# A change to a kernel

A Trainium2 kernel in Tile. Each change is traced through the code before it is run; then its result is given, and at the end why.

## The inputs

From the reference program:

~~~python
D_MODEL = 1024
BATCH = 1
SEQ = 1024
DEPTH = 2
N_META = 16
HEAD_DIM = 64
A_Q_HEADS = D_MODEL // HEAD_DIM
A_KV_HEADS = A_Q_HEADS // 4
IDX_HEADS = 8
IDX_DIM = 64
B_HEADS = D_MODEL // HEAD_DIM
D_FF = 4 * D_MODEL
BLOCK = 128
TOPK_MAX = 256
ROPE_THETA = 10000.0
EPS = 1e-6
N_A = DEPTH // 2
N_B = DEPTH - N_A
A_Q_W = A_Q_HEADS * HEAD_DIM
A_KV_W = A_KV_HEADS * HEAD_DIM
IDX_Q_W = IDX_HEADS * IDX_DIM
A_SPLITS = (A_Q_W, A_Q_W + A_KV_W, A_Q_W + 2 * A_KV_W,
            A_Q_W + 2 * A_KV_W + IDX_Q_W, A_Q_W + 2 * A_KV_W + IDX_Q_W + IDX_DIM)
A_IN_W = A_SPLITS[-1] + IDX_HEADS
B_W = B_HEADS * HEAD_DIM
KV_IN_W = 2 * B_W + B_HEADS
kernel_name = "yoco_dsa_fox_hybrid"
_drawn_inputs = setup_inputs
def setup_inputs(seed: int = 0) -> dict:
    key = jax.random.key(seed)
    ks = jax.random.split(key, 18)
    def dense(k, shape, fan_in, scale=1.0):
        return jax.random.normal(k, shape, jnp.float32) * (scale * fan_in ** -0.5)
    def gain(k, shape):
        return 1.0 + 0.02 * jax.random.normal(k, shape, jnp.float32)
    kv_kv = dense(ks[11], (D_MODEL, 2 * B_W), D_MODEL)
    kv_f = dense(ks[17], (D_MODEL, B_HEADS), D_MODEL, 0.25)
    return {
        "x": jax.random.normal(ks[0], (BATCH, SEQ, D_MODEL), jnp.float32),
        "meta_tokens": jax.random.normal(ks[1], (N_META, D_MODEL), jnp.float32),
        "attn_norm": gain(ks[2], (DEPTH, D_MODEL)),
        "mlp_norm": gain(ks[3], (DEPTH, D_MODEL)),
        "mlp_w1": dense(ks[4], (DEPTH, D_MODEL, D_FF), D_MODEL),
        "mlp_w2": dense(ks[5], (DEPTH, D_FF, D_MODEL), D_FF),
        "a_w_in": dense(ks[6], (N_A, D_MODEL, A_IN_W), D_MODEL),
        "a_q_gain": gain(ks[7], (N_A, HEAD_DIM)),
        "a_k_gain": gain(ks[8], (N_A, HEAD_DIM)),
        "a_w_out": dense(ks[9], (N_A, A_Q_W, D_MODEL), A_Q_W),
        "kv_norm": gain(ks[10], (D_MODEL,)),
        "kv_w": jnp.concatenate([kv_kv, kv_f], axis=1),
        "kv_f_bias": jax.random.uniform(ks[12], (B_HEADS,), jnp.float32, 1.0, 4.0),
        "kv_k_gain": gain(ks[13], (HEAD_DIM,)),
        "b_w_q": dense(ks[14], (N_B, D_MODEL, B_W), D_MODEL),
        "b_q_gain": gain(ks[15], (N_B, HEAD_DIM)),
        "b_w_out": dense(ks[16], (N_B, B_W, D_MODEL), B_W),
    }
def setup_inputs(seed=0):
    import zlib
    import numpy as np
    out = dict(_drawn_inputs(seed))
    spreads = {}
    factors = {'attn_norm': 3.578,
     'a_q_gain': 8.0,
     'a_k_gain': 8.0,
     'kv_norm': 8.0,
     'kv_k_gain': 8.0,
     'b_q_gain': 8.0}
    for name, (base, spread) in spreads.items():
        noise = np.random.default_rng([zlib.crc32(name.encode()), seed]).standard_normal(out[name].shape)
        drawn = base * np.exp(spread * noise) if base else spread * noise
        out[name] = __import__('jax').numpy.asarray(drawn.astype(out[name].dtype))
    for name, factor in factors.items():
        out[name] = (out[name] * factor).astype(out[name].dtype)
    return out
~~~

## The kernel

This version passes the check below. Parts that the changes do not touch are left out, as marked.

~~~python
import math
from contextlib import ExitStack
from itertools import islice
import concourse.bass as bass
import concourse.tile as tile
from concourse import mybir
from concourse.masks import make_identity
from concourse._compat import with_exitstack
F32 = mybir.dt.float32
F32R = mybir.dt.float32r
I32 = mybir.dt.int32
AF = mybir.ActivationFunctionType
OP = mybir.AluOpType
PSUM = bass.MemoryType.PSUM
P = 128
D = 1024
NK = D // P
SEQ = 1024
NMETA = 16
T = SEQ + NMETA
NB = SEQ // P
NW = NB + 1
HD = 64
AH = 16
AG = 4
IH = 8
FF = 4096
TOPK = 256
EPS = 1e-6
NEG = -1.0e30
FAR = -3.0e38
QW, KW = 1024, 256
CH_A = ((0, 348), (348, 346), (694, 346))
CH_Q = ((NMETA, 342), (NMETA + 342, 342), (NMETA + 684, 340))
# ... lines 35 to 40 stand in the diff
ROPE_POOL = tuple(f"q{i}" for i in range(8)) + ("k0", "k1")
WHOLE_B = 4
LAGB = (6, 3)
FILLS = (7, 8, 7, 8)
BPB = (1, 1, 1, 1, 1, 1, 2, 2)
L = [NMETA + P * (b + 1) for b in range(NB)]
SC_OFF = {}
_o = 0
for _b in range(1, NB):
    SC_OFF[_b] = _o
    _o += L[_b]
SC_W = _o
SPARE = NK * T - SC_W
WIN = [(0, NMETA)] + [(NMETA + P * b, P) for b in range(NB)]
VWIN = [(P * b, P) for b in range(NB)] + [(SEQ, NMETA)]
# ... lines 56 to 64 left out
    return cs + [(K0, L[b] - K0)] if b > 3 else cs
def chunks_of(n):
    parts = -(-n // 400)
    size = -(-n // parts)
    size += size % 2
    out, s = [], 0
    while s < n:
        out.append((s, min(size, n - s)))
        s += size
    return out
@with_exitstack
def trunk(ctx: ExitStack, tc: tile.TileContext, x, meta_tokens, attn_norm, mlp_norm, mlp_w1, mlp_w2,
          a_w_in, a_q_gain, a_k_gain, a_w_out, kv_norm, kv_w, kv_f_bias, kv_k_gain,
          b_w_q, b_q_gain, b_w_out, rope_cos, rope_sin, out):
    nc = tc.nc
# ... lines 80 to 92 stand in the diff
    sel = cst.tile([P, P], F32, name="sel")
    nc.vector.memset(sel, 0.0)
    nc.vector.memset(sel[0:HD, 0:HD], -0.5 / HD)
    nc.vector.memset(sel[HD:P, HD:P], -0.5 / HD)
    sel2 = cst.tile([P, 2], F32, name="sel2")
    nc.vector.memset(sel2, 0.0)
# ... lines 99 to 105 stand in the diff
    G_AQ, G_AK, G_BK, G_BQ = (gains[:, i:i + 1] for i in range(4))
    ng = cst.tile([P, 4, NK], F32, name="ng")
    def copy(dst, src, scale=1.0):
        nc.scalar.activation(dst, src, AF.Copy, scale=scale)
    def f32(ap):
        return ap.bitcast(F32)
    def split(hi, lo, src, pool=False):
        copy(hi, src)
        (nc.gpsimd if pool else nc.vector).tensor_tensor(lo, src, f32(hi), OP.subtract)
    n_w = [0]
    def w_tiles():
        n_w[0] += 1
        i = n_w[0]
        return (wp.tile([P, NK, P], F32, tag="wr", name=f"wr{i}"), wp.tile([P, NK, P], F32R, tag="wh", name=f"wh{i}"),
                wp.tile([P, NK, P], F32R, tag="wl", name=f"wl{i}"))
    def weights(w, c0, n, r0=0, gain=None, pool=False):
        raw, wh, wl = w_tiles()
        nc.sync.dma_start(raw[:, :, 0:n], w[r0:r0 + D, c0:c0 + n].rearrange("(k p) m -> p k m", p=P))
        if gain is not None:
            nc.gpsimd.tensor_tensor(raw[:, :, 0:n], raw[:, :, 0:n],
                                    gain.rearrange("p (k o) -> p k o", o=1).to_broadcast([P, NK, n]), OP.mult)
        split(wh[:, :, 0:n], wl[:, :, 0:n], raw[:, :, 0:n], pool)
        return wh, wl
    def wide_weights(w, c0, gain=None):
        out_ = []
        for half in range(2):
            raw, wh, wl = (t.rearrange("p k m -> p (k m)").rearrange("p (k m) -> p k m", k=NK // 2) for t in w_tiles())
            nc.sync.dma_start(raw, w[half * 512:half * 512 + 512, c0:c0 + 256].rearrange("(k p) m -> p k m", p=P))
            if gain is not None:
                g = gain[:, 4 * half:4 * half + 4]
                nc.gpsimd.tensor_tensor(raw, raw, g.rearrange("p (k o) -> p k o", o=1).to_broadcast([P, NK // 2, 256]),
                                        OP.mult)
            split(wh, wl, raw)
            out_.append((wh, wl))
        return out_
    def gemm(w, c0, n, xh, xl, chunks, evac, r0=0, gain=None, pool=False):
        wh, wl = weights(w, c0, n, r0, gain, pool)
        outs = [bank("pt" if n_w[0] % 2 else "ps") for _ in chunks]
        for k in range(NK):
            for j, (a, b) in enumerate(((wh, xh), (wh, xl), (wl, xh))):
                for o, (s, m) in zip(outs, chunks):
                    nc.tensor.matmul(o[0:n, 0:m], a[:, k, 0:n], b[:, k, s:s + m],
                                     start=(k == 0 and j == 0), stop=(k == NK - 1 and j == 2))
            if k == NK - 1:
                evac([(o, s, m) for o, (s, m) in zip(outs, chunks)])
            yield
    def gemm_c(w, c0, n, xh, xl, chunks, evac, gain=None, pool=False, fine=False):
        wh, wl = weights(w, c0, n, 0, gain, pool)
        post = None
        for s, m in chunks:
            o = bank()
            for k in range(NK):
                for j, (a, b) in enumerate(((wh, xh), (wh, xl), (wl, xh))):
                    nc.tensor.matmul(o[0:n, 0:m], a[:, k, 0:n], b[:, k, s:s + m],
                                     start=(k == 0 and j == 0), stop=(k == NK - 1 and j == 2))
                if fine and k in (2, 5):
                    if post is not None:
                        post()
                        post = None
                    yield
            if post is not None:
                post()
            post = evac(o, s, m)
            yield
        if post is not None:
            post()
    def gemm_v(w, c0, xh, xl, evac, gain=None):
        ws = wide_weights(w, c0, gain)
        for t, (t0, n) in enumerate(VWIN):
            o = bank()
            for half, (wh, wl) in enumerate(ws):
# ... lines 177 to 183 left out
    def weave(*gs):
        live = [[g[0], g[1], 0, g[2] if len(g) > 2 else 1.0] for g in gs]
# ... lines 186 to 190 left out
    def run(g):
        for _ in g:
            pass
    def pump(g, n):
        for _ in range(n):
            if next(g, "end") == "end":
                return False
        return True
    def chain(*gs):
        for g in gs:
            yield from g
    def newton(y, v, y2):
        nc.vector.scalar_tensor_tensor(y2, v, -0.5 * EPS, y2, OP.add, OP.mult)
        nc.vector.scalar_tensor_tensor(y, y2, 1.5, y, OP.add, OP.mult)
    def rsqrt_small(v, y, y2):
        nc.scalar.activation(y2, v, AF.Ln)
        nc.scalar.activation(y, y2, AF.Exp, scale=-0.5)
# ... lines 208 to 212 left out
    HWID = SQW
    def head_norm(hp, o, s, m, gain, dst, sqt, nb, ee=None):
        n_hn[0] += 1
        i = n_hn[0]
        src = o[:, 0:m]
        sq = sqt[:, 0:m]
        nc.scalar.activation(sq, src, AF.Square)
        return lambda: head_norm_rest(hp, i, src, sq, s, m, gain, dst, nb, ee)
    def head_norm_rest(hp, i, src, sq, s, m, gain, dst, nb, ee):
        ss = bank("pt" if ee is None else "ps")
        nc.tensor.matmul(ss[:, 0:m], sel, sq, start=True, stop=True)
        v = ss[:, 0:m]
        ln = hp.tile([P, HWID], F32, tag="ln", name=f"ln{i}", bufs=1)[:, 0:m]
# ... lines 226 to 232 left out
        nc.scalar.activation(y, ln, AF.Exp, scale=-0.5)
# ... lines 234 to 241 left out
    FULL = [P, NK, T]
    s3 = big.tile([P, IH, T], F32R, tag="A", name="qis")
    scb = big.tile(FULL, F32, tag="B", name="sc")
# ... lines 245 to 253 left out
    att_in = tc.alloc_tile_pool(name="att_in", bufs=1, reuse_waits="tile")
# ... lines 255 to 261 left out
    xp = tc.alloc_tile_pool(name="xp", bufs=1, reuse_waits="tile")
    xh = xp.tile(FULL, F32R, name="xh")
    xl = xp.tile(FULL, F32R, name="xl")
# ... lines 265 to 269 left out
    def prenorm():
        for t, (t0, n) in enumerate(WIN):
            xt = vaf[:, t % 4 * D:t % 4 * D + D]
# ... lines 273 to 275 left out
            ss, v, y, y2 = (x_st[0:n, t, i:i + 1] for i in range(4))
# ... lines 277 to 283 left out
            for c in range(2):
                pt = bank("pt").rearrange("p (j q) -> p j q", j=4)
# ... lines 286 to 291 left out
    with tc.tile_pool(name="inw", bufs=2, reuse_waits="tile") as iw:
        rc = iw.tile([P, T], F32, name="rc", bufs=1)
        rs = iw.tile([P, T], F32, name="rs", bufs=1)
        def rope(src, dst, rows, name, s, m):
            rot = iw.tile([P, HWID], F32, tag="rot", name=f"rot{name}_{s}", bufs=3)[0:rows, 0:m]
            src, c, sn = src[0:rows, 0:m], rc[0:rows, s:s + m], rs[0:rows, s:s + m]
# ... lines 298 to 338 left out
            def evac(o, s, m):
                raw = raw_tile(f"qi{mi}", s)
                copy(raw[:, 0:m], o[:, 0:m])
                rope(raw, raw[:, 0:m], P, f"qi{mi}", s, m)
                e, o = s3[:, 2 * mi, s:s + m], s3[:, 2 * mi + 1, s:s + m]
                r0, r1 = raw[0:HD, 0:m], raw[HD:P, 0:m]
                copy(e[0:HD], r0)
                copy(o[HD:P], r1)
                nc.vector.tensor_tensor(e[HD:P], r0, f32(e[0:HD]), OP.subtract)
                nc.vector.tensor_tensor(o[0:HD], r1, f32(o[HD:P]), OP.subtract)
            return evac
        def k_evac(mi):
            def evac(o, s, m):
                raw = raw_tile(f"k{mi}", s)
                rest = head_norm(iw, o, s, m, G_AK, raw[:, 0:m], sqa[:, s:], 1)
                def post():
                    rest()
                    rope(raw, ka[:, mi, s:s + m], P, f"k{mi}", s, m)
                return post
# ... lines 358 to 362 left out
            def evac(o, s, m):
                raw = raw_tile(f"q{mi}", s)
                nc.scalar.activation(sqa[:, s:s + m], o[:, 0:m], AF.Square)
                copy(raw[:, 0:m], o[:, 0:m], G_AQ)
                if mi == 0 and s == 0:
                    qas.append(big.tile(FULL, F32, tag="A", name="qa"))
                rope(raw, qas[0][:, mi, s:s + m], P, f"q{mi}", s, m)
                if not ends(s):
                    return None
                def post():
                    for t, (t0, n) in enumerate(WIN):
                        nc.tensor.matmul(rqb[0][:, t * AH + 2 * mi:t * AH + 2 * mi + 2], sqa[:, t0:t0 + P], sel2,
                                         start=True, stop=True)
                return post
# ... lines 377 to 455 left out
        def a_gemm(c0, n, evac, chunks=CH_A, fine=False, pool=True):
# ... lines 457 to 482 left out
        qa = qas[0]
# ... lines 484 to 494 left out
    with tc.tile_pool(name="atw", bufs=2, reuse_waits="tile") as aw:
# ... lines 496 to 500 left out
        qs_ = [aw.tile([P, AH, P], F32R, name=f"qs{i}", bufs=1) for i in range(2)]
# ... lines 502 to 518 left out
        def pv_out(po, g, t0, n, name):
            pov = po[:, 0:4 * n].rearrange("p (i e q) -> p i e q", i=2, e=2)
            for c0, e in ((0, 0), (HD, 1)):
                dst = qa[c0:c0 + HD, 2 * g:2 * g + 2, t0:t0 + n]
                copy(dst, pov[HD - c0:P - c0, :, e])
                nc.vector.tensor_tensor(dst, dst, pov[c0:c0 + HD, :, e], OP.add)
        def meta_block():
            qs = q_stack(0, qsm)
            o = bank()
            M = NMETA
# ... lines 529 to 535 left out
            st = aw.tile([M, 2, AH], F32, name="stm", bufs=1)
# ... lines 537 to 548 left out
            pt = bank()
# ... lines 550 to 554 left out
            for g in range(AG):
                po = bank()
# ... lines 557 to 566 left out
        def unit(b, g, qs, pr):
            n = L[b]
            bias = bias0 if b == 0 else scs(b)
# ... lines 570 to 573 left out
            for j in range(4):
# ... lines 575 to 577 left out
                for ci, (s, m) in enumerate(cs):
# ... lines 579 to 582 left out
                    dst = nm[:, 0, j:j + 1] if ci == len(cs) - 1 else mx[:, j, ci:ci + 1]
# ... lines 584 to 586 left out
                if j % 2:
                    pair = slice(j - 1, j + 1)
                    nc.vector.tensor_tensor(nm[:, 1, pair], nm[:, 0, pair], sn8[:, w + j - 1:w + j + 1], OP.mult)
                    for i in (j - 1, j):
                        nc.scalar.activation(pr[i][:, 0:n], pr[i][:, 0:n], AF.Exp, bias=nm[:, 1, i:i + 1],
                                             scale=sp8[:, w + i:w + i + 1], accum_out=nm[:, 2, i:i + 1])
                    nc.vector.reciprocal(nm[:, 3, pair], nm[:, 2, pair])
                    for i in (j - 1, j):
                        nc.gpsimd.tensor_scalar(pr[i][:, 0:n], pr[i][:, 0:n], nm[:, 3, i:i + 1], 0.0, OP.mult, OP.add)
                    yield
# ... lines 597 to 601 left out
        def pv_stream(units):
            steps = [(b, g, pr, kb) for b, g, pr in units for kb in range(b + 2)]
            ths = {}
            def front(i):
# ... lines 606 to 608 left out
                rows, q0 = (NMETA, Q0) if rest else (P, 0)
                n = P - q0
                pt = bank("pt")
                for j in range(4):
                    nc.tensor.transpose(pt[0:rows, j * n:j * n + n], pr[j][q0:P, c0:c0 + rows], ident[q0:P, q0:P])
                full = whole(b, i)
                th = aw.tile([P, 2, 512], F32 if full else F32R, tag="th", name=f"th{i}", bufs=3)
                if full:
                    copy(th[0:rows, 0, 0:4 * n], pt[0:rows, 0:4 * n])
                else:
                    split(th[0:rows, 0, 0:4 * n], th[0:rows, 1, 0:4 * n], pt[0:rows, 0:4 * n])
# ... lines 620 to 622 left out
            for i, (b, g, pr, kb) in enumerate(steps):
                if i + LOOK < len(steps):
                    front(i + LOOK)
                if kb == 0:
                    po = bank("po")
                th, rows, n = ths.pop(i)
                first, last = kb == 0, kb == b + 1
                dst = po.rearrange("p (j q) -> p j q", j=4)[:, :, P - n:]
                src = th[0:rows, :, 0:4 * n].rearrange("p v (j q) -> p v j q", j=4)
                if whole(b, i):
                    nc.tensor.matmul(dst, f32(va[0:rows, kb, g, :]), src[:, 0], start=first, stop=last)
                else:
                    for v in range(2):
                        nc.tensor.matmul(dst, va[0:rows, kb, g, :], src[:, v], start=(first and v == 0),
                                         stop=(last and v == 1))
                if kb == b + 1:
                    pv_out(po, g, NMETA + P * b, P, f"{b}_{g}")
                yield
        meta = meta_block()
        units = [(b, g, []) for b in range(NB) for g in range(AG)]
        pvs = pv_stream(units)
        qs = {0: q_stack(NMETA, qs_[0])}
        for u, (b, g, pr) in enumerate(units):
            if g == 1 and b + 1 < NB:
                qs[b + 1] = q_stack(NMETA + P * (b + 1), qs_[(b + 1) % 2])
            todo = [(unit(b, g, qs[b], pr), 4 * len(key_chunks(b)) + 2)]
            if u >= LAG:
                n = units[u - LAG][0] + 2
                todo.append((islice(pvs, n), n))
            if b < 5:
                n = min(THR_A[b], 36)
                todo.append((islice(thr, n), n))
            weave(*todo)
            if u == 20 - 1:
                run(thr)
            if u == 0:
                k_stack(ks0, L[1], K0)
            if u == 1:
                k_stack(ks1, K0, T)
            if u in (5, 6, 7):
                next(meta, None)
# ... lines 664 to 708 stand in the diff
                for j in range(4):
# ... lines 710 to 769 stand in the diff
    with tc.tile_pool(name="bw", bufs=2, reuse_waits="tile") as bw:
        F0, F1 = 96, 112
        rt = bw.tile([P, 3, NW], F32, name="rt", bufs=1)
        rtok = rt[:, 1]
        cq = bw.tile([P, NB, AH], F32, name="cq", bufs=1)
        sqb = ep.tile([P, T], F32, tag="sq", name="sqb")
        z = bw.tile([P, T], F32, tag="kr", name="z")
        c8 = bw.tile([P, T], F32, tag="kr", name="c8")
        fb = bw.tile([P, 1], F32, name="fb", bufs=1)
        zz, cc, vv, yy = z[F0:F1], c8[F0:F1], vb_[F0:F1], sqb[F0:F1]
        def f_evac(outs):
            for o, s, m in outs:
                nc.vector.tensor_tensor(zz[:, s:s + m], o[F0:F1, 0:m], yy[:, s:s + m], OP.mult)
            nc.vector.tensor_scalar(zz, zz, fb[F0:F1], None, OP.add)
            nc.vector.scalar_tensor_tensor(cc, zz, -1.0, zz, OP.mult, OP.min)
            nc.scalar.activation(cc, cc, AF.Exp)
            nc.scalar.activation(cc, cc, AF.Ln, bias=1.0)
            nc.vector.scalar_tensor_tensor(zz, zz, 0.0, cc, OP.min, OP.subtract)
            nc.vector.tensor_tensor_scan(cc, zz, zz, 0.0, OP.add, OP.min)
            nc.vector.tensor_scalar(cc, cc, -8.0, None, OP.mult)
            nc.sync.dma_start(cdr, cc)
        def c_columns():
            ct = bank()
            for b in range(NB):
                t0 = NMETA + P * b
                nc.tensor.transpose(ct[:, b * AH:b * AH + AH], cc[:, t0:t0 + P], ident[F0:F1, F0:F1])
            copy(cq, ct[:, 0:NB * AH].rearrange("p (b h) -> p b h", h=AH), -1.0)
        forget = gemm(kv_w, 2 * D + AH - F1, F1, xh, xl, CH_A, f_evac, gain=G_KV)
        pump(forget, NK - 1)
        nc.sync.dma_start(fb[F0:F1], kv_f_bias.rearrange("(p o) -> p o", o=1))
        mean_square(vb_, CH_A)
        for c in range(3):
            pt = bank().rearrange("p (j q) -> p j q", j=4)
            for j in range(3):
                t0, n = WIN[3 * c + j]
                nc.tensor.transpose(pt[:, j, :], vb_[:, t0:t0 + P], ident)
            nc.vector.tensor_copy(rt[:, 0, 3 * c:3 * c + 3], pt[:, 0:3, 0])
        rsqrt_small(rt[:, 0], rt[:, 1], rt[:, 2])
        rsqrt_small(vv, yy, zz)
        nc.vector.tensor_scalar(vb_, vb_, -0.5 * EPS, None, OP.mult)
        run(forget)
# ... lines 811 to 814 left out
        def bk_evac(mi):
            def evac(o, s, m):
                if s == 0:
                    kr[mi] = bw.tile([P, T], F32, tag="kr", name=f"kr{mi}")
                return head_norm(bw, o, s, m, G_BK, kr[mi][:, s:s + m], sq_tile(), 2, vb_)
            return evac
        vst = {}
        def bv_evac(t):
            def evac(o, s, m):
                if s == 0:
                    vst[t] = bw.tile([P, NW, 2, P], F32R, tag="bvs", name=f"bvs{t}")
                raw = sqb[:, 2 * SQW:2 * SQW + m]
                copy(raw, o[:, 0:m])
                return lambda: v_rest(t, raw, s, m)
            return evac
        def v_rest(t, raw, s, m):
            pt = bank().rearrange("p (j q) -> p j q", j=4)
            ws = [(w, t0, n) for w, (t0, n) in enumerate(WIN) if s <= t0 < s + m]
            for j, (w, t0, n) in enumerate(ws):
                nc.tensor.transpose(pt[0:n, j, :], raw[:, t0 - s:t0 - s + n], ident)
            for j, (w, t0, n) in enumerate(ws):
                src = pt[0:n, j].rearrange("p (i d) -> p i d", i=2)
                hi, lo = vst[t][0:n, w, :, 0:HD], vst[t][0:n, w, :, HD:P]
                copy(hi, src, rtok[0:n, w:w + 1])
                nc.vector.scalar_tensor_tensor(lo, src, rtok[0:n, w:w + 1], f32(hi), OP.mult, OP.subtract)
        qb_ = big.tile(FULL, F32, tag="B", name="qb")
        def bq_evac(mi):
            def evac(o, s, m):
                return head_norm(bw, o, s, m, G_BQ, qb_[:, mi, s:s + m], sq_tile(), 2, vb_)
# ... lines 844 to 873 left out
        def stage_q(h, half):
            a0, a1 = HD * (h % 2), HD * (h % 2) + HD
            o0, o1 = HD - a0, P - a0
            qs = bw.tile([P, 512], F32R, tag=f"bq{half}", name=f"bq{h}_{half}", bufs=1)
# ... lines 878 to 881 left out
        def fox_unit(h, half, st, pr):
# ... lines 883 to 885 left out
            qs = st[half][-1]
            pr[:] = [None] * 4
            for j in JORD:
# ... lines 889 to 895 left out
                for ci, (s, m) in enumerate(cs):
# ... lines 897 to 902 left out
                    dst = nm[:, 0, j:j + 1] if ci == len(cs) - 1 else mx[:, j, ci:ci + 1]
# ... lines 904 to 906 left out
                if j in (JORD[1], JORD[3]):
# ... lines 908 to 916 left out
                    yield
# ... lines 918 to 920 left out
        def fox_stream(units):
            steps = [(h, half, pr, kb) for h, half, pr in units for kb in range(4 * half + 5)]
            ths = {}
            def front(i):
                h, half, pr, kb = steps[i]
                rows = NMETA if kb == 0 else P
                c0 = 0 if kb == 0 else NMETA + P * (kb - 1)
                j0 = max(0, kb - 1 - 4 * half)
                pt = bank("pt")
                for j in range(j0, 4):
                    nc.tensor.transpose(pt[:, j * P:j * P + P], pr[j][:, c0:c0 + P], ident)
                full = whole_b(h, i)
                th = bw.tile([P, 2, 512], F32 if full else F32R, tag="bth", name=f"bth{h}_{half}_{kb}", bufs=LOOKB + 1)
                if full:
                    copy(th[0:rows, 0, j0 * P:], pt[0:rows, j0 * P:])
                else:
                    split(th[0:rows, 0, j0 * P:], th[0:rows, 1, j0 * P:], pt[0:rows, j0 * P:])
# ... lines 938 to 940 left out
            for i, (h, half, pr, kb) in enumerate(steps):
                if i + LOOKB < len(steps):
                    front(i + LOOKB)
                if kb == 0:
                    po = bank("po")
                th, rows, j0 = ths.pop(i)
                last = 4 * half + 4
                v_kb = vst[h // 2][0:rows, kb, h % 2, :]
                if whole_b(h, i):
                    nc.tensor.matmul(po[:, j0 * P:], f32(v_kb), th[0:rows, 0, j0 * P:], start=kb == 0, stop=kb == last)
                else:
                    for v in range(2):
                        nc.tensor.matmul(po[:, j0 * P:], v_kb, th[0:rows, v, j0 * P:],
                                         start=(kb == 0 and v == 0), stop=(kb == last and v == 1))
                if kb == last:
                    a0, a1 = HD * (h % 2), HD * (h % 2) + HD
                    c0 = NMETA + 512 * half
                    dst = qb_[a0:a1, h // 2, c0:c0 + 512]
                    copy(dst, po[HD - a0:P - a0])
                    nc.vector.tensor_tensor(dst, dst, po[a0:a1], OP.add)
                yield
        units = [(h, half, []) for h in range(AH) for half in range(2)]
# ... lines 963 to 965 left out
        st = {0: [stage_0(0)]}
        for u, (h, half, pr) in enumerate(units):
            t = h // 2
            if half == 0:
                st[h].append(stage_1(h))
            elif h + 1 < AH:
                st[h + 1] = [stage_0(h + 1)]
            if half == 0 and h % 2 == 0:
                if u:
                    run(fill)
                fill = qkv(t + 1) if t + 1 < NK else iter(())
            todo = [(fox_unit(h, half, st[h], pr), (6, 13)[half])]
            if u:
                goal = sum(nv[i % 2] for i in range(u)) - LAGB[u % 2]
                n = max(0, goal - done)
                done += n
                todo.append((islice(pvs, n), n, PACE))
            n = FILLS[u % 4]
            todo.append((islice(fill, n), n))
            weave(*todo)
        run(pvs)
# ... lines 987 to 1007 stand in the diff
def rope_tables():
    import numpy as np
    half = HD // 2
    inv = np.float32(1.0) / np.power(10000.0, np.arange(0, HD, 2) / HD).astype(np.float32)
    ang = (np.arange(T, dtype=np.float32)[None, :] * inv[:, None]).astype(np.float64)
    cos, sin = np.cos(ang).astype(np.float32), np.sin(ang).astype(np.float32)
    c = np.concatenate([cos] * 4, axis=0)
    s = np.concatenate([-sin, sin] * 2, axis=0)
    assert c.shape == (4 * half, T)
    return np.ascontiguousarray(c), np.ascontiguousarray(s)
def kernel(**inputs):
    import numpy as _np
    import concourse.bacc as _bacc
    import concourse.tile as _tile
# ... lines 1022 to 1027 left out
    for name, a in named:
        arrays[f"in_{name}_dram"] = a
        args.append(nc.dram_tensor(f"in_{name}_dram", a.shape, _mybir.dt.from_np(a.dtype), kind="ExternalInput").ap())
    args.append(nc.dram_tensor("out_0_dram", _OUT, _mybir.dt.float32, kind="ExternalOutput").ap())
# ... lines 1032 to 1035 left out
~~~

## The check

Each version is built for the chip and then run in the instruction-level simulator with its race detector on. The run must end, and the outputs must be finite and agree with the reference within bounds. A version can fail by a data race, a semaphore race, a deadlock, NaN or inf, wrong values, a read of memory that it has not written, or a refusal by the build. The simulator fills memory that was never written with NaN and refuses most reads of bytes that still belong to an earlier tile. Tile gives a tile its slot at its first write; tiles of one tag take their slots in the order in which the code first writes them, while other ready work may be reordered; a deadlock over slots is found when the kernel is built.

## Change 1, to the kernel above

~~~diff
--- before.py
+++ after.py
@@ -35,6 +35,7 @@
 CH_B = ((NMETA, 512), (NMETA + 512, 512))
 CH_V = ((0, NMETA + 256), (NMETA + 256, 256), (NMETA + 512, 256), (NMETA + 768, 256))
 SQW = 348
+HMAX = T // 2
 LOOKB = 2
 PACE = 1.0
 JORD = (3, 2, 1, 0)
@@ -80,13 +81,16 @@
     x = x[0]
     out = out[0]
     cst = ctx.enter_context(tc.tile_pool(name="cst", bufs=1))
-    ps = ctx.enter_context(tc.tile_pool(name="ps", bufs=1, space=PSUM))
+    psum = {}
+    def open_banks(name):
+        psum["p"] = tc.alloc_tile_pool(name=name, bufs=1, space=PSUM, reuse_waits="tile")
+    open_banks("psa")
     wp = ctx.enter_context(tc.tile_pool(name="wp", bufs=2))
     big = ctx.enter_context(tc.tile_pool(name="big", bufs=1))
     n_ps = [0]
     def bank(tag="ps"):
         n_ps[0] += 1
-        return ps.tile([P, 512], F32, tag=tag, name=f"ps{n_ps[0]}", bufs={"ps": 4, "pt": 3, "po": 1}[tag])
+        return psum["p"].tile([P, 512], F32, tag=tag, name=f"ps{n_ps[0]}", bufs={"ps": 4, "pt": 3, "po": 1}[tag])
     nc.scalar.preload_act_table_set("natural_log_exp_and_others")
     ident = cst.tile([P, P], F32, name="ident")
     make_identity(nc, ident)
@@ -99,7 +103,7 @@
     nc.vector.memset(sel2[0:HD, 0:1], 1.0 / HD)
     nc.vector.memset(sel2[HD:P, 1:2], 1.0 / HD)
     ones = cst.tile([P, P], F32, name="ones")
-    nc.vector.memset(ones, 1.0 / D)
+    nc.vector.memset(ones, -0.5 / D)
     eps = cst.tile([P, 1], F32, name="eps")
     nc.vector.memset(eps, EPS)
     gains = cst.tile([P, 6], F32, name="gains")
@@ -664,45 +668,92 @@
         run(pvs)
     att_in.release()
     ep = tc.alloc_tile_pool(name="ep", bufs=1, reuse_waits="tile")
-    def feed(h, mi, gain, s0, xh, xl, acc, name):
-        sl = h[:, mi, s0:]
-        if gain is None:
-            split(xh[:, mi, s0:], xl[:, mi, s0:], sl)
-        else:
-            g = gain[:, mi:mi + 1]
-            copy(xh[:, mi, s0:], sl, g)
-            nc.vector.scalar_tensor_tensor(xl[:, mi, s0:], sl, g, f32(xh[:, mi, s0:]), OP.mult, OP.subtract)
-        if mi == 0:
-            nc.scalar.activation(acc[:, s0:], sl, AF.Square)
-        else:
-            sq = ep.tile([P, T], F32, tag="sq", name=f"fsq{name}{mi}")
-            nc.scalar.activation(sq[:, s0:], sl, AF.Square)
-            nc.gpsimd.tensor_tensor(acc[:, s0:], acc[:, s0:], sq[:, s0:], OP.add)
     def mean_square(acc, chunks):
         for s, m in chunks:
             ss = bank()
             nc.tensor.matmul(ss[:, 0:m], ones, acc[:, s:s + m], start=True, stop=True)
-            nc.vector.tensor_scalar(acc[:, s:s + m], ss[:, 0:m], EPS, None, OP.add)
-    def project_out(att, w, h, chunks, s0, xh, xl, acc, gain, resid, name):
+            nc.vector.tensor_scalar(acc[:, s:s + m], ss[:, 0:m], -2.0, EPS, OP.mult, OP.add)
+    def pieces(H):
+        n = -(-H // 512)
+        return [(i * (H // n), H // n) for i in range(n)]
+    def op_tile(pool, tag, name, n):
+        return pool.tile([P, n, 2, 4 * HMAX], F32R, tag=tag, name=name)
+    def normed(h, s0, H, half, gain, y, st, ops):
+        a = s0 + half * H
+        for j in range(4):
+            for i in range(2):
+                k = j + 4 * i
+                dst = st[j][:, i, 0:H]
+                nc.vector.scalar_tensor_tensor(dst, h[:, k, a:a + H], gain[:, k:k + 1], y[:, a:a + H], OP.mult, OP.mult)
+                hi, lo = ops[i]
+                split(hi[:, j], lo[:, j], dst)
+            yield
+    def project_out(att, w, h, s0, H, gain, resid, y, st, ops, name):
+        pcs = pieces(H)
         with tc.tile_pool(name=f"op{name}", bufs=1, reuse_waits="tile") as op:
-            ah = op.tile(FULL, F32R, name=f"ah{name}")
-            al = op.tile(FULL, F32R, name=f"al{name}")
-            for k in range(NK):
-                split(ah[:, k, s0:], al[:, k, s0:], att[:, k, s0:])
-            def out_evac(mi):
+            hl = []
+            for half in range(2):
+                a = s0 + half * H
+                ah = op.tile([P, NK, HMAX], F32R, name=f"ah{name}{half}")
+                al = op.tile([P, NK, HMAX], F32R, name=f"al{name}{half}")
+                hl.append((ah, al, a))
+            sq = ep.tile([P, 2, HMAX], F32, tag="sq", name=f"osq{name}")
+            def out_evac(half, mi):
+                a = s0 + half * H
                 def evac(outs):
                     for o, s, m in outs:
-                        nc.vector.tensor_tensor(h[:, mi, s:s + m], h[:, mi, s:s + m], o[:, 0:m], OP.add)
-                    feed(h, mi, gain, s0, xh, xl, acc, name)
+                        nc.vector.tensor_tensor(h[:, mi, a + s:a + s + m], h[:, mi, a + s:a + s + m], o[:, 0:m], OP.add)
+                    sl = h[:, mi, a:a + H]
+                    if mi == 0:
+                        nc.scalar.activation(y[:, a:a + H], sl, AF.Square)
+                        return
+                    q = sq[:, mi % 2, 0:H]
+                    nc.scalar.activation(q, sl, AF.Square)
+                    if mi < NK - 1:
+                        nc.gpsimd.tensor_tensor(y[:, a:a + H], y[:, a:a + H], q, OP.add)
                 return evac
-            gs = [gemm(w, mi * P, P, ah, al, chunks, out_evac(mi)) for mi in range(NK)]
+            def rnorm(half):
+                a = s0 + half * H
+                q, t = sq[:, (NK - 1) % 2, 0:H], sq[:, NK % 2, 0:H]
+                for s, m in pcs:
+                    ss = bank("pt")[:, 0:m]
+                    ln, yy, tt = q[:, s:s + m], y[:, a + s:a + s + m], t[:, s:s + m]
+                    nc.tensor.matmul(ss, ones, yy, start=True, stop=False)
+                    nc.tensor.matmul(ss, ones, ln, start=False, stop=True)
+                    nc.scalar.activation(ln, ss, AF.Ln, bias=eps, scale=-2.0)
+                    nc.scalar.activation(yy, ln, AF.Exp, scale=-0.5)
+                    nc.vector.tensor_tensor(tt, yy, yy, OP.mult)
+                    newton(yy, ss, tt)
+            def halves(half):
+                ah, al, a = hl[half]
+                for k in range(NK):
+                    split(ah[:, k, 0:H], al[:, k, 0:H], att[:, k, a:a + H])
+            def part(half, mi):
+                ah, al, _ = hl[half]
+                return gemm(w, mi * P, P, ah, al, pcs, out_evac(half, mi))
+            halves(0)
+            g = part(0, 0)
             if resid is not None:
-                pump(gs[0], NK - 1)
+                pump(g, NK - 1)
                 resid(op)
-            run(chain(*gs))
+            run(g)
+            run(part(0, 1))
+            halves(1)
+            for mi in range(2, NK):
+                run(part(0, mi))
+            nrm = normed(h, s0, H, 0, gain, y, st, ops)
+            for mi in range(NK):
+                g = part(1, mi)
+                if mi == 0:
+                    pump(g, 3)
+                    rnorm(0)
+                run(g)
+                if 1 <= mi <= 4:
+                    pump(nrm, 1)
+            rnorm(1)
     def x_transposed(op):
         for t, (t0, n) in enumerate(WIN):
-            xt = op.tile([P, D], F32, tag="xt2", name=f"xt2{t}", bufs=3)
+            xt = op.tile([P, D], F32, tag="xt2", name=f"xt2{t}", bufs=2)
             nc.sync.dma_start(xt[0:n], x_rows(t))
             for c in range(2):
                 pt = bank().rearrange("p (j q) -> p j q", j=4)
@@ -710,60 +761,212 @@
                     k = 4 * c + j
                     nc.tensor.transpose(pt[:, j, 0:n], xt[0:n, k * P:(k + 1) * P], ident[0:n, 0:n])
                 copy(ht[:, 4 * c:4 * c + 4, t0:t0 + n], pt[:, :, 0:n])
+    A11, A12, S1, S2, S3, S4, A22 = range(7)
+    def mlp(att, w_out, h, layer, s0, H, tag, gain, resid, after):
+        pcs = pieces(H)
+        NP, W0 = len(pcs), pcs[0][1]
+        NPAIR = FF // 256
+        w1, w2 = mlp_w1[layer], mlp_w2[layer]
+        with tc.tile_pool(name=f"st{layer}", bufs=1, reuse_waits="tile") as sp:
+            st = [sp.tile([P, 2, HMAX], F32, name=f"st{layer}{j}") for j in range(4)]
+            t1 = op_tile(big, tag, f"opa{layer}", 2)
+            def view(t, i):
+                return [t[:, i, v, 0:4 * H].rearrange("p (j m) -> p j m", j=4) for v in range(2)]
+            ops = {A11: view(t1, 0), A12: view(t1, 1)}
+            y = ep.tile([P, T], F32, tag="acc", name=f"rn{layer}")
+            project_out(att, w_out, h, s0, H, gain, resid, y, st, [ops[A11], ops[A12]], "ao"[layer])
+            psum["p"].release()
+            with tc.tile_pool(name=f"mlp{layer}", bufs=1, reuse_waits="tile") as mp, \
+                    tc.tile_pool(name=f"psm{layer}", bufs=4, space=PSUM, reuse_waits="tile") as pm_:
+                n_acc = [0]
+                def accum():
+                    n_acc[0] += 1
+                    return pm_.tile([P, 2, 512], F32, tag="acc", name=f"ac{layer}_{n_acc[0]}")
+                def pv(t):
+                    return t[:, 0:NP, 0:W0]
+                def sv(a):
+                    return a.rearrange("p (c m) -> p c m", c=NP)
+                t2 = op_tile(ep, "xl", f"opb{layer}", 2)
+                t3 = op_tile(mp, "op3", f"opc{layer}", 3)
+                ops.update({S1: view(t2, 0), S2: view(t2, 1), S3: view(t3, 0), S4: view(t3, 1), A22: view(t3, 2)})
+                b = s0 + H
+                for j in range(4):
+                    x2 = mp.tile([P, 2, HMAX], F32, tag="x2", name=f"x2_{layer}{j}")
+                    s1 = mp.tile([P, HMAX], F32, tag="s1", name=f"s1_{layer}{j}")[:, 0:H]
+                    x11, x12, x21, x22 = st[j][:, 0, 0:H], st[j][:, 1, 0:H], x2[:, 0, 0:H], x2[:, 1, 0:H]
+                    for x_, k in ((x21, j), (x22, j + 4)):
+                        nc.vector.scalar_tensor_tensor(x_, h[:, k, b:b + H], gain[:, k:k + 1], y[:, b:b + H],
+                                                       OP.mult, OP.mult)
+                    def put(o, src):
+                        split(ops[o][0][:, j], ops[o][1][:, j], src)
+                    nc.gpsimd.tensor_tensor(s1, x21, x22, OP.add)
+                    put(A22, x22)
+                    put(S1, s1)
+                    nc.gpsimd.tensor_tensor(s1, s1, x11, OP.subtract)
+                    put(S2, s1)
+                    nc.gpsimd.tensor_tensor(x21, x11, x21, OP.subtract)
+                    put(S3, x21)
+                    nc.gpsimd.tensor_tensor(x12, x12, s1, OP.subtract)
+                    put(S4, x12)
+                q11 = ep.tile([P, 2, HMAX], F32, tag="sq", name=f"q11_{layer}")
+                q12 = sp.tile([P, 2, HMAX], F32, tag=f"st{layer}0", name=f"q12_{layer}")
+                q2 = sp.tile([P, 2, HMAX], F32, tag=f"st{layer}1", name=f"q2_{layer}")
+                qs = ep.tile([P, 2, HMAX], F32, tag="acc", name=f"qs_{layer}")
+                rdr = tc.dram_tile([4, 7, P, 4, H], F32, name=f"rdr{layer}")
+                n_g = [0]
+                def w_op(src):
+                    i = n_g[0]
+                    n_g[0] += 1
+                    pool, tg = ((wp, "wh"), (wp, "wl"), (mp, "wg"))[i % 3]
+                    g = pool.tile([P, 2, 4, P], F32R, tag=tg, name=f"g{layer}_{i}", bufs=2)
+                    split(g[:, 0], g[:, 1], src)
+                    return g[:, 0], g[:, 1]
+                raws = {}
+                def w_raw(n):
+                    if n >= NPAIR:
+                        n -= NPAIR
+                        blk, m = n // 4, n % 4
+                        src = w2[blk * D:blk * D + D, m * 256:m * 256 + 256].rearrange("(j t p) m -> t p j m", t=2, p=P)
+                        n += NPAIR
+                    else:
+                        src = w1[:, n * 256:n * 256 + 256].rearrange("(t j p) m -> t p j m", t=2, p=P)
+                    r1 = wp.tile([P, 4, 256], F32, tag="wr", name=f"ra{layer}_{n}", bufs=2)
+                    r2 = mp.tile([P, 4, 256], F32, tag="raw2", name=f"rb{layer}_{n}", bufs=2)
+                    nc.sync.dma_start(r1, src[0])
+                    nc.sync.dma_start(r2, src[1])
+                    raws[n] = r1[:, :, 0:P], r1[:, :, P:], r2[:, :, 0:P], r2[:, :, P:]
+                def w_sum(n, i, a, c):
+                    t = mp.tile([P, 4, P], F32, tag="wt", name=f"t{layer}_{n}_{i}", bufs=4)
+                    nc.gpsimd.tensor_tensor(t, a, c, OP.subtract)
+                    return t
+                def product(t, g, x_, start, stop):
+                    (wh, wl), (xh, xl) = g, x_
+                    for j in range(4):
+                        for v, (a, c) in enumerate(((wh, xh), (wh, xl), (wl, xh))):
+                            for i, (o, m) in enumerate(pcs):
+                                nc.tensor.matmul(t[:, i, 0:m], a[:, j, :], c[:, j, o:o + m],
+                                                 start=start and j == 0 and v == 0,
+                                                 stop=stop and j == 3 and v == 2, skip_group_check=True)
+                def rsq(q):
+                    nc.vector.scalar_tensor_tensor(q, q, 0.0, q, OP.max, OP.mult)
+                def out(n, o, src):
+                    nc.sync.dma_start(rdr[n // 4, o, :, n % 4, :], src)
+                def hq(n, t, o):
+                    a = s0 + t * H
+                    return sv(h[:, 2 * (n % 4) + o, a:a + H])
+                def add(dst, t):
+                    nc.vector.tensor_tensor(dst, dst, pv(t), OP.add)
+                n_ld = [0]
+                def refresh(n, o):
+                    blk = (n + 1 - NPAIR) // 4
+                    if (n + 1) % 4 or n + 1 < NPAIR or blk > 3:
+                        return
+                    for hh in range(2):
+                        i = n_ld[0]
+                        n_ld[0] += 1
+                        ld = sp.tile([P, 2, HMAX], F32, tag=f"st{layer}{2 + i % 2}", name=f"ld{layer}_{i}")[:, :, 0:H]
+                        nc.sync.dma_start(ld, rdr[blk, o, :, 2 * hh:2 * hh + 2, :])
+                        split(ops[o][0][:, 2 * hh:2 * hh + 2], ops[o][1][:, 2 * hh:2 * hh + 2], ld)
+                w_raw(0)
+                prev = None
+                for n in range(2 * NPAIR + 1):
+                    up, e = n < NPAIR, n % 2
+                    live = n < 2 * NPAIR
+                    if live:
+                        b11, b12, b21, b22 = raws.pop(n)
+                        a = accum()
+                        product(a, w_op(b11), ops[A11], True, False)
+                        refresh(n, A11)
+                        u1, u2 = q11[:, e, 0:H], q12[:, e, 0:H]
+                        u3, c21, s1, s2 = q2[:, 0, 0:H], q2[:, 1, 0:H], qs[:, 0, 0:H], qs[:, 1, 0:H]
+                        if up:
+                            copy(sv(u1), pv(a))
+                        else:
+                            add(hq(n, 0, 0), a)
+                        tm1 = w_sum(n, 1, b12, b11)
+                        c = accum()
+                        product(c, w_op(tm1), ops[S1], True, False)
+                        refresh(n, S1)
+                        tm2 = w_sum(n, 2, b22, tm1)
+                        product(a, w_op(tm2), ops[S2], False, False)
+                        refresh(n, S2)
+                        if up:
+                            copy(sv(u2), pv(a))
+                        else:
+                            add(hq(n, 0, 1), a)
+                    if prev is not None:
+                        pn, pb22, pc, pu2, ps2 = prev
+                        product(pc, w_op(pb22), ops[S4], False, True)
+                        refresh(pn, S4)
+                        if pn < NPAIR:
+                            add(sv(pu2), pc)
+                            rsq(pu2)
+                            out(pn, A12, pu2)
+                            nc.gpsimd.tensor_tensor(ps2, pu2, ps2, OP.subtract)
+                            out(pn, S4, ps2)
+                        else:
+                            add(hq(pn, 0, 1), pc)
+                            if pn >= 2 * NPAIR - 4:
+                                after(mp, accum, 2 * (pn % 4))
+                                after(mp, accum, 2 * (pn % 4) + 1)
+                    if not live:
+                        break
+                    if n + 1 < 2 * NPAIR:
+                        w_raw(n + 1)
+                    tm3 = w_sum(n, 3, b22, b12)
+                    product(a, w_op(tm3), ops[S3], False, False)
+                    refresh(n, S3)
+                    if up:
+                        copy(sv(u3), pv(a))
+                        add(sv(u3), c)
+                        rsq(u3)
+                        out(n, A22, u3)
+                    else:
+                        add(hq(n, 1, 1), a)
+                        add(hq(n, 1, 1), c)
+                    b = accum()
+                    product(b, w_op(b21), ops[A12], True, True)
+                    refresh(n, A12)
+                    if up:
+                        add(sv(u1), b)
+                        rsq(u1)
+                        out(n, A11, u1)
+                    else:
+                        add(hq(n, 0, 0), b)
+                    tm4 = w_sum(n, 4, b21, tm2)
+                    product(a, w_op(tm4), ops[A22], False, True)
+                    refresh(n, A22)
+                    if up:
+                        nc.scalar.activation(sv(c21), pv(a), AF.Relu)
+                        nc.scalar.activation(c21, c21, AF.Square)
+                        nc.gpsimd.tensor_tensor(s1, c21, u3, OP.add)
+                        out(n, S1, s1)
+                        nc.gpsimd.tensor_tensor(c21, u1, c21, OP.subtract)
+                        out(n, S3, c21)
+                        nc.gpsimd.tensor_tensor(s2, s1, u1, OP.subtract)
+                        out(n, S2, s2)
+                    else:
+                        add(hq(n, 1, 0), a)
+                    prev = n, b22, c, u2, s2
+        open_banks(f"ps{layer}")
     ht = big.tile(FULL, F32, tag="B", name="ht")
-    xh = big.tile(FULL, F32R, tag="A", name="xh0")
-    xl = ep.tile(FULL, F32R, tag="xl", name="xl0")
-    acc = ep.tile([P, T], F32, tag="acc", name="acc0")
-    project_out(qa, a_w_out[0], ht, CH_A, 0, xh, xl, acc, ng[:, 0], x_transposed, "a")
-    def mlp(h, layer, chunks, s0, xh, xl, acc, after):
-        w1, w2 = mlp_w1[layer], mlp_w2[layer]
-        with tc.tile_pool(name=f"mlp{layer}", bufs=2, reuse_waits="tile") as mp:
-            rh = mp.tile(FULL, F32R, name=f"rh{layer}", bufs=1)
-            rl = mp.tile(FULL, F32R, name=f"rl{layer}", bufs=1)
-            mean_square(acc, chunks)
-            r2 = mp.tile([P, T], F32, name=f"r2{layer}", bufs=1)
-            for s, m in chunks:
-                nc.vector.reciprocal(r2[:, s:s + m], acc[:, s:s + m])
-            acc2 = ep.tile([P, T], F32, tag="acc", name=f"acc{layer + 1}") if layer == 0 else None
-            def up_evac(c, mi):
-                def evac(outs):
-                    for o, s, m in outs:
-                        r = mp.tile([P, 512], F32, tag="r", name=f"r{layer}{c}{mi}_{s}")
-                        nc.scalar.activation(r[:, 0:m], o[:, 0:m], AF.Relu)
-                        nc.gpsimd.tensor_tensor(r[:, 0:m], r[:, 0:m], r[:, 0:m], OP.mult)
-                        split(rh[:, mi, s:s + m], rl[:, mi, s:s + m], r[:, 0:m])
-                return evac
-            def down_evac(c, mi):
-                last = c == FF // D - 1
-                def evac(outs):
-                    for o, s, m in outs:
-                        u = mp.tile([P, 512], F32, tag="u", name=f"u{layer}{c}{mi}_{s}")
-                        nc.vector.tensor_tensor(u[:, 0:m], o[:, 0:m], r2[:, s:s + m], OP.mult)
-                        (nc.vector if last else nc.gpsimd).tensor_tensor(h[:, mi, s:s + m], h[:, mi, s:s + m],
-                                                                         u[:, 0:m], OP.add)
-                    if last and layer == 0:
-                        after(mp, mi, acc2)
-                return evac
-            for c in range(FF // D):
-                run(chain(*[gemm(w1, c * D + mi * P, P, xh, xl, chunks, up_evac(c, mi)) for mi in range(NK)]))
-                for mi in range(NK):
-                    g = gemm(w2, mi * P, P, rh, rl, chunks, down_evac(c, mi), r0=c * D)
-                    if layer and c == FF // D - 1 and mi:
-                        pump(g, 5)
-                        after(mp, mi - 1, None)
-                    run(g)
-            if layer:
-                after(mp, NK - 1, None)
-        return acc2
     xb = {}
     hsp = tc.dram_tile([P, NK, T], F32, name="hsp")
-    def to_b(mp, mi, acc2):
+    def to_b(mp, accum, mi):
         if mi == 0:
-            xb["h"] = big.tile(FULL, F32R, tag="A", name="xhb")
-            xb["l"] = ep.tile(FULL, F32R, tag="xl", name="xlb")
-        feed(ht, mi, None, 0, xb["h"], xb["l"], acc2, "b")
+            xb["acc"] = ep.tile([P, T], F32, tag="acc", name="acc1")
+            nc.scalar.activation(xb["acc"], ht[:, mi], AF.Square)
+        else:
+            sq = ep.tile([P, T], F32, tag="sq", name=f"fsq{mi}")
+            nc.scalar.activation(sq, ht[:, mi], AF.Square)
+            nc.gpsimd.tensor_tensor(xb["acc"], xb["acc"], sq, OP.add)
         nc.sync.dma_start(hsp[:, mi, NMETA:], ht[:, mi, NMETA:])
-    vb_ = mlp(ht, 0, CH_A, 0, xh, xl, acc, to_b)
+    mlp(qa, a_w_out[0], ht, 0, 0, T // 2, "A", ng[:, 0], x_transposed, to_b)
+    vb_ = xb["acc"]
+    xb["h"] = big.tile(FULL, F32R, tag="A", name="xhb")
+    xb["l"] = ep.tile(FULL, F32R, tag="xl", name="xlb")
+    for k in range(NK):
+        split(xb["h"][:, k], xb["l"][:, k], ht[:, k])
     xh, xl = xb["h"], xb["l"]
     cdr = tc.dram_tile([AH, T], F32, name="cdr")
     G_KV, G_ATT = ng[:, 2], ng[:, 3]
@@ -987,21 +1190,18 @@
     h2 = big.tile(FULL, F32, tag="A", name="h2")
     for mi in range(NK):
         nc.sync.dma_start(h2[:, mi, NMETA:], hsp[:, mi, NMETA:])
-    xl = ep.tile(FULL, F32R, tag="xl", name="xl1")
-    acc = ep.tile([P, T], F32, tag="acc", name="acc9")
-    xh = big.tile(FULL, F32R, tag="B", name="xh1")
-    project_out(qb_, b_w_out[0], h2, CH_B, NMETA, xh, xl, acc, ng[:, 1], None, "o")
-    def to_out(mp, mi, _):
-        ot = mp.tile([P, NB, P], F32, tag="ot", name=f"ot{mi}")
+    def to_out(mp, accum, mi):
+        ot = mp.tile([P, NB, P], F32, tag="raw2", name=f"ot{mi}", bufs=2)
+        pt = accum()
+        for j in range(NB):
+            t0 = NMETA + P * j
+            nc.tensor.transpose(pt[:, j // 4, (j % 4) * P:(j % 4) * P + P], h2[:, mi, t0:t0 + P], ident)
         for half in range(2):
-            pt = bank()
-            for j in range(4):
-                t0 = NMETA + P * (4 * half + j)
-                nc.tensor.transpose(pt[:, j * P:j * P + P], h2[:, mi, t0:t0 + P], ident)
-            copy(ot[:, 4 * half:4 * half + 4], pt.rearrange("p (j q) -> p j q", j=4))
+            copy(ot[:, 4 * half:4 * half + 4], pt[:, half].rearrange("p (j q) -> p j q", j=4))
         nc.sync.dma_start(out[:, mi * P:mi * P + P].rearrange("(b p) d -> p b d", p=P), ot)
-    mlp(h2, 1, CH_B, NMETA, xh, xl, acc, to_out)
+    mlp(qb_, b_w_out[0], h2, 1, NMETA, SEQ // 2, "B", ng[:, 1], None, to_out)
     ep.release()
+    psum["p"].release()
 _INS = ["x", "meta_tokens", "attn_norm", "mlp_norm", "mlp_w1", "mlp_w2", "a_w_in", "a_q_gain", "a_k_gain",
         "a_w_out", "kv_norm", "kv_w", "kv_f_bias", "kv_k_gain", "b_w_q", "b_q_gain", "b_w_out"]
 _OUT = (1, 1024, 1024)
~~~

### Trace

**Step 1. The hunks, in order.**
- Constant `HMAX = T // 2` = 520.
- PSUM pool: `ps` becomes `psum["p"]`, opened by `open_banks`, with the same 4+3+1 banks.
- `ones` goes from 1/D to -0.5/D.
- `feed` is removed and `mean_square` rescales. `project_out` works in column halves with `ah/al` of [P, 8, 520], `sq` (ep tag `sq`), `y` (tag `acc`), and `st` and `ops` as outputs. `xt2` bufs go from 3 to 2.
- A new `mlp` uses seven block products. Its SBUF comes from pool `st{layer}`, pool `mlp{layer}` (tags op3, x2, s1, wg, raw2, wt), ep tags `xl`, `sq`, `acc`, big tag `A` or `B`, and wp tags. It also has DRAM tile `rdr` and PSUM pool `psm` (4 × 2 banks).
- `to_b` and the split into `xhb`/`xlb` move. `to_out` uses `accum` and tag `raw2`. A final `psum["p"].release()` is added.

**Step 2. The new scale of `ones`.** `mean_square` computes `ss * -2.0 + EPS`. With ss = -0.5·ms this gives ms + EPS, as before. In `rnorm`, `AF.Ln, bias=eps, scale=-2.0` gives ln(ms+eps) and Exp at -0.5 gives the root. `newton(yy, ss, tt)` adds -0.5·EPS to -0.5·ms, multiplies by y², adds 1.5 and multiplies by y: a correct Newton step. Uses of `ones` in omitted lines, if any, cannot be seen.

**Step 3. Does every square enter the sum?** mi = 0 writes `y` and mi = 1..6 add to it. mi = 7 stays in `sq[:, 1]`. `rnorm` takes q = sq[:, 7 % 2] and adds it by a second matmul with `start=False`. All eight are counted. The `ln` write over q follows the matmul that reads the same columns, and Tile tracks that.

**Step 4. Is `att` overwritten too early?** `t1` has tag "A" in layer 0, where `qa` lives. `halves(1)` comes before the first `pump(nrm, 1)`, so the last reads of `qa` precede the first write of `t1`. Layer 1 uses "B" with `qb_` in the same way.

**Step 5. The algebra.** With A = columns × k and B the weights:
- a = A11·B11. c = S1·T1, with T1 = b12-b11. T2 = b22-T1.
- a + S2·T2 is U2. a + S3·T3 is U3, with T3 = b22-b12.
- tm4 = b21-T2, so a + A22·tm4 is C21.
- u3 = U3 + c is C22, read while c holds only S1·T1.
- c + S4·b22 added to U2 is C12.
- u1 = A11·B11 + A12·b21 is C11.

The activation sums are S1 = x21+x22, S2 = S1-x11, S3 = x11-x21 and S4 = x12-S2. Both the j loop and the `up` path form exactly these. The values are right.

**Step 6. Hidden layout and `refresh`.** n = 0 writes hidden rows 0..255 to rdr[0, o, :, 0], and `"(j t p) m -> t p j m"` reads row 256j + 128t + p, which matches. At n = 15, blk = 0; at n = 27, blk = 3, holding pairs 12..15, whose last S4 was written in trip 16. At n = 31, blk = 4 returns. S4 for pn = 15 reloads in trip 16, before its next use in trip 17.

**Step 7. PSUM.** For H = 520, `pieces` gives (0,260) and (260,260), one bank each. For H = 512 it gives one piece of 512. Each start flag clears its own bank, and a, b and c occupy different banks, so no group loses its bits. Four tiles of two banks make 8, after the old pool is released. In trip 29 of layer 1, a, c, pt1 and pt2 come before b. The b tile needs the slot of a finished pt, and slots come from a free pool, so it gets one.

**Step 8. Ring tags.** raw2: in trip n the S4 product of n-1 consumes pb22 before `w_raw(n + 1)`, so two slots suffice. wt: tm1..tm4 fit four slots.

**Step 9. SBUF in `project_out`, bytes per partition.**
- wp: 3 tags × 2 × 4096 = 24576.
- big: A and B, 2 × 33280 = 66560.
- ep: xl 33280 + sq 4160 + acc 4160 = 41600.
- st: 4 × 2 × 520 × 4 = 16640.
- op: ah/al 4 × 8 × 520 × 4 = 66560, and xt2 2 × 4096 = 8192.

The sum is 224128. cst adds at least ident, sel and ones at 512 each plus `ng` at 128, so about 225800. The Trainium skill's SBUF page gives 224 KiB = 229376 active, and 208 KiB after the DMA scratch. The old `project_out` already came to 24576 + 66560 + 41600 + 66560 + 12288 = 211584 plus at least 1664, which is above 212992. The passing code therefore has more than 208 KiB, and the lines that might shrink the scratch are left out. The hard ceiling stays 229376, and this phase is below it.

**Step 10. SBUF in the product loop.** `st{layer}` is still open around `mlp{layer}`; only `op` has closed.
- wp 24576, big 66560, ep 41600 and st 16640 make 149376.
- op3: 3 × 2 × 2080 × 4 = 49920.
- x2: 2 × 520 × 4 = 4160. s1: 2080.
- wg: 2 × (2·4·128·4 = 4096) = 8192.
- raw2: 2 × (4·256·4 = 4096) = 8192.
- wt: 4 × (4·128·4 = 2048) = 8192.
- The mlp pool is 80736.

The total is 230112 before cst. That is 736 above 229376, and with cst's 1664 or more it is at least 231776, about 2400 over.

**Step 11. Can any term be smaller?** `t2` is already inside ep's `xl`; `q12`, `q2` and `ld` reuse the st tags; `q11` and `qs` reuse `sq` and `acc`; the `g` tiles share wh and wl. None is counted twice. x2 and s1 have tags of their own and share with nothing. ep, big and wp stay open because `ht`, `t1`, `t2` and the weights live there. The old mlp phase took 24576 + 66560 + 41600 + 87104 = 219840 plus cst and fitted.

**Step 12. Weighing.** The arithmetic, block order, slot rings and PSUM banks trace clean. The one fault found is space: the pools open in the product loop exceed even the full 224 KiB per partition, with no scratch deducted. Placement happens at build time, ahead of any simulated instruction. The forecast is that the build refuses the kernel for lack of SBUF. The remaining doubt is whether the builder packs pools more tightly than a sum over tags.

Verdict before the run: the build refuses it (chance of passing: 12 in 100).

### Result

The version was refused by the build.

~~~text
ValueError: Not enough space for pool "mlp0" with 78.84375 kb per partition, max_allocated=0 in MemoryType.SB. There was 75.25 kb per partition left
  Pool allocated at kernel.py:779
  line 1233, in kernel: trunk(tc, *args)
~~~

## Trying a fix

Step 10 found this: its 80736 bytes are the message's 78.84375 kb for "mlp0", against 75.25 kb left, 3680 bytes too many. A repair must free that much; `x2`, dead once the operand loop ends, can share `raw2`, whose weight loads start afterwards.

~~~diff
--- before.py
+++ after.py
@@ -792,5 +792,5 @@
                 b = s0 + H
                 for j in range(4):
-                    x2 = mp.tile([P, 2, HMAX], F32, tag="x2", name=f"x2_{layer}{j}")
+                    x2 = mp.tile([P, 2, HMAX], F32, tag="raw2", name=f"x2_{layer}{j}", bufs=2)
                     s1 = mp.tile([P, HMAX], F32, tag="s1", name=f"s1_{layer}{j}")[:, 0:H]
                     x11, x12, x21, x22 = st[j][:, 0, 0:H], st[j][:, 1, 0:H], x2[:, 0, 0:H], x2[:, 1, 0:H]
~~~

Dropping tag `x2` saves 4160 bytes, and widening the two `raw2` slots from 4096 to 4160 costs 128: 76704 bytes, or 74.90625 kb, fits 75.25 with 352 bytes spare. All four `x2` tiles are written before `w_raw(0)`, so their slots come free without waiting on later loads. Layer 1 has the same sizes. The remaining risk is a hidden fault in the loop, chiefly `to_out` sharing `raw2` near the end; passing is the likelier outcome. Chance of passing: 73 in 100.

The patched version passed the check.

The run confirms that the smaller pool fits in both layers and that the check finds no further fault behind the refusal; the patched version was not run on a chip. The patch cures the fault. It gives up the separate space of `x2`: the `raw2` load in `w_raw(0)` must now wait for a slot that `x2` has used. Only 352 bytes stay spare by the forecast's sum. `s1` still holds a tag of its own.

## Why change 1 failed

The message, whose figure step 10's sum matches, gives the rule: a pool is refused when the sum over its tags, slot size times slots, exceeds what the pools still open have left per partition. Before the change the MLP pool opened after `project_out` had closed its own, with no `st{layer}` pool held around it. The change keeps that pool open for the whole product loop.

On a chip. The build refuses this version, so no program exists and nothing reaches a chip.

The trace in hindsight. The forecast was right, and step 10 decided it: its sum for the mlp pool is the message's figure to the byte. Its "about 2400 over" is a sound floor. The message puts the shortfall at 3680 bytes; of the active size on the SBUF skill page, `cst` and whatever the build reserves together take 2944, where step 9 counted 1664 for four of the tiles of `cst`.

Step 9 had inferred from the old `project_out` that more than 208 KiB is available. The message confirms it, because 149376 open plus 77056 left is 226432 before `cst`, already above 212992. The doubt in step 12, whether the builder "packs pools more tightly than a sum over tags", is settled too: the pool is charged exactly that sum.

Step 11 had pointed at the place to save, since "x2 and s1 have tags of their own and share with nothing". The passing run agrees with the tracing of values, rings and banks in steps 2 to 8. Any use of `ones` in omitted lines (step 2) rested on lines left out.

To carry over. When a change adds or enlarges a pool, or keeps one open for longer, add up every open pool in bytes, the largest tile of each tag times `bufs`, at the moment each pool opens. A sum above the partition's active size cannot fit; one below it must still leave room for whatever scratch the build reserves. Here one short-lived tile with a tag of its own decided the build.
